# A change to a kernel

A Trainium2 kernel in Tile for eight cores. Each change is traced through the code before it is run; then its result is given, and at the end why.

## The reference

~~~python
import math
import jax, jax.numpy as jnp
from jax import lax
import numpy as np
D_MODEL = 1024
BATCH = 1
SEQ = 1024
DEPTH = 1
RWKV_HEAD = 64
D_RWKV = D_MODEL // 2
N_RWKV_HEADS = D_RWKV // RWKV_HEAD
DECAY_LORA = 64
AAA_LORA = 64
GATE_LORA = 160
LN_X_EPS = 64e-5
D_CONV = D_MODEL // 2
CONV_WIDTH = 3
N_MEM = 256
N_XHEADS = 4
XHEAD_DIM = D_MODEL // N_XHEADS
D_FF = 4 * D_MODEL
RMS_EPS = 1e-6
SPLITS = (D_RWKV, D_RWKV, D_RWKV, DECAY_LORA, AAA_LORA, GATE_LORA,
          D_CONV, D_CONV, D_CONV,
          D_MODEL, D_MODEL)
D_IN = sum(SPLITS)
RWKV_COLS = 3 * D_RWKV + DECAY_LORA + AAA_LORA + GATE_LORA
kernel_name = "hybrid_rwkv7_shortconv_xattn_block"
def rms_norm(x, g):
    xf = x.astype(jnp.float32)
    y = xf * lax.rsqrt(jnp.mean(xf * xf, axis=-1, keepdims=True) + RMS_EPS)
    return (y * g.astype(jnp.float32)).astype(x.dtype)
def token_shift(p):
    return jnp.pad(p[:, :-1], ((0, 0), (1, 0), (0, 0)))
def wkv7_scan(r, w, k, v, a, b):
    bsz, _, h, n = r.shape
    def step(state, inp):
        r_t, w_t, k_t, v_t, a_t, b_t = inp
        sa = jnp.einsum("bhvk,bhk->bhv", state, a_t)
        state = (state * w_t[:, :, None, :]
                 + sa[..., None] * b_t[:, :, None, :]
                 + v_t[..., None] * k_t[:, :, None, :])
        return state, jnp.einsum("bhvk,bhk->bhv", state, r_t)
    xs = tuple(jnp.moveaxis(t, 1, 0) for t in (r, w, k, v, a, b))
    s0 = jnp.zeros((bsz, h, n, n), jnp.float32)
    _, ys = lax.scan(step, s0, xs)
    return jnp.moveaxis(ys, 0, 1)
def rwkv7_branch(r, k, v, wd, ad, gd, w0, w_lora_w, a0, w_lora_a, w_lora_g,
                 k_k, k_a, r_k, ln_x_w, ln_x_b):
    bsz, s, _ = r.shape
    f32 = jnp.float32
    log_w = -jax.nn.softplus(-(w0 + jnp.tanh(wd) @ w_lora_w)) - 0.5
    decay = jnp.exp(-jnp.exp(log_w.astype(f32)))
    a = jax.nn.sigmoid(a0 + ad @ w_lora_a)
    g = jax.nn.sigmoid(gd) @ w_lora_g
    def heads(t):
        return t.reshape(bsz, s, N_RWKV_HEADS, RWKV_HEAD).astype(f32)
    kk = heads(k * k_k)
    kk = kk / jnp.maximum(jnp.sqrt(jnp.sum(kk * kk, axis=-1, keepdims=True)), 1e-12)
    k = k * (1.0 + (a - 1.0) * k_a)
    rh, kh, vh, ah, wh = heads(r), heads(k), heads(v), heads(a), heads(decay)
    y = wkv7_scan(rh, wh, kh, vh, -kk, kk * ah)
    mu = jnp.mean(y, axis=-1, keepdims=True)
    var = jnp.mean(jnp.square(y - mu), axis=-1, keepdims=True)
    y = (y - mu) * lax.rsqrt(var + LN_X_EPS)
    y = y.reshape(bsz, s, D_RWKV) * ln_x_w.astype(f32) + ln_x_b.astype(f32)
    bonus = jnp.sum(rh * kh * r_k.astype(f32), axis=-1, keepdims=True) * vh
    y = y + bonus.reshape(bsz, s, D_RWKV)
    return y.astype(r.dtype) * g
def short_conv_branch(bg, cg, xc, conv_w):
    u = cg * xc
    y = lax.conv_general_dilated(
        u, conv_w.astype(u.dtype), window_strides=(1,),
        padding=[(CONV_WIDTH - 1, 0)],
        dimension_numbers=("NWC", "WIO", "NWC"),
        feature_group_count=D_CONV)
    return bg * y
def memory_cross_attention(h, mem_n, w_q, w_kv, w_xo):
    bsz, s, _ = h.shape
    n_mem = mem_n.shape[1]
    q = (h @ w_q).reshape(bsz, s, N_XHEADS, XHEAD_DIM)
    k, v = jnp.split(mem_n @ w_kv, 2, axis=-1)
    k = k.reshape(bsz, n_mem, N_XHEADS, XHEAD_DIM)
    v = v.reshape(bsz, n_mem, N_XHEADS, XHEAD_DIM)
    scores = jnp.einsum("bshd,bmhd->bhsm", q, k).astype(jnp.float32) / math.sqrt(XHEAD_DIM)
    probs = jax.nn.softmax(scores, axis=-1).astype(v.dtype)
    o = jnp.einsum("bhsm,bmhd->bshd", probs, v).reshape(bsz, s, D_MODEL)
    return o @ w_xo
def setup_float32(seed: int = 0) -> dict:
    key = jax.random.key(0)
    ks = jax.random.split(key, 32)
    it = iter(range(32))
    f32 = jnp.float32
    L = DEPTH
    def nrm(shape, scale):
        return scale * jax.random.normal(ks[next(it)], shape, f32)
    def gain(shape):
        return 1.0 + 0.05 * jax.random.normal(ks[next(it)], shape, f32)
    return {
        "x": nrm((BATCH, SEQ, D_MODEL), 1.0),
        "mem": nrm((BATCH, N_MEM, D_MODEL), 1.0),
        "norm_mix": gain((L, D_MODEL)),
        "w_in": nrm((L, D_MODEL, D_IN), D_MODEL ** -0.5),
        "b_gate": nrm((L, 2 * D_MODEL), 0.01),
        "mu_shift": jax.random.uniform(ks[next(it)], (L, RWKV_COLS), f32),
        "w0": jax.random.uniform(ks[next(it)], (L, D_RWKV), f32, -6.0, -1.0),
        "w_lora_w": nrm((L, DECAY_LORA, D_RWKV), 0.1 * DECAY_LORA ** -0.5),
        "a0": nrm((L, D_RWKV), 0.1),
        "w_lora_a": nrm((L, AAA_LORA, D_RWKV), AAA_LORA ** -0.5),
        "w_lora_g": nrm((L, GATE_LORA, D_RWKV), GATE_LORA ** -0.5),
        "k_k": 0.85 + nrm((L, D_RWKV), 0.05),
        "k_a": gain((L, D_RWKV)),
        "r_k": nrm((L, N_RWKV_HEADS, RWKV_HEAD), 0.1),
        "ln_x_w": gain((L, D_RWKV)),
        "ln_x_b": nrm((L, D_RWKV), 0.01),
        "conv_w": nrm((L, CONV_WIDTH, 1, D_CONV), CONV_WIDTH ** -0.5),
        "w_proj_a": nrm((L, D_RWKV, D_MODEL), D_RWKV ** -0.5),
        "w_proj_b": nrm((L, D_CONV, D_MODEL), D_CONV ** -0.5),
        "w_out_mix": nrm((L, D_MODEL, D_MODEL), D_MODEL ** -0.5),
        "norm_xattn": gain((L, D_MODEL)),
        "norm_mem": gain((L, D_MODEL)),
        "w_q": nrm((L, D_MODEL, D_MODEL), D_MODEL ** -0.5),
        "w_kv": nrm((L, D_MODEL, 2 * D_MODEL), D_MODEL ** -0.5),
        "w_xo": nrm((L, D_MODEL, D_MODEL), D_MODEL ** -0.5),
        "norm_mlp": gain((L, D_MODEL)),
        "w_up": nrm((L, D_MODEL, D_FF), D_MODEL ** -0.5),
        "w_down": nrm((L, D_FF, D_MODEL), D_FF ** -0.5),
        "norm_final": gain((D_MODEL,)),
    }
def reference_float32(x, mem, norm_mix, w_in, b_gate, mu_shift, w0, w_lora_w, a0, w_lora_a,
              w_lora_g, k_k, k_a, r_k, ln_x_w, ln_x_b, conv_w, w_proj_a, w_proj_b,
              w_out_mix, norm_xattn, norm_mem, w_q, w_kv, w_xo, norm_mlp, w_up,
              w_down, norm_final):
    offsets = np.cumsum(SPLITS)[:-1].tolist()
    for i in range(DEPTH):
        h = rms_norm(x, norm_mix[i])
        p = h @ w_in[i]
        p_rw = p[..., :RWKV_COLS]
        p_rw = p_rw + (token_shift(p_rw) - p_rw) * mu_shift[i]
        p = jnp.concatenate([p_rw, p[..., RWKV_COLS:]], axis=-1)
        r, k, v, wd, ad, gd, cb, cc, cx, ga, gb = jnp.split(p, offsets, axis=-1)
        out_a = rwkv7_branch(r, k, v, wd, ad, gd, w0[i], w_lora_w[i], a0[i], w_lora_a[i],
                             w_lora_g[i], k_k[i], k_a[i], r_k[i], ln_x_w[i], ln_x_b[i])
        out_b = short_conv_branch(cb, cc, cx, conv_w[i])
        bg_a, bg_b = jnp.split(b_gate[i], 2)
        merged = (jax.nn.sigmoid(ga + bg_a) * (out_a @ w_proj_a[i])
                  + jax.nn.sigmoid(gb + bg_b) * (out_b @ w_proj_b[i]))
        x = x + merged @ w_out_mix[i]
        mem_n = rms_norm(mem, norm_mem[i])
        x = x + memory_cross_attention(rms_norm(x, norm_xattn[i]), mem_n,
                                       w_q[i], w_kv[i], w_xo[i])
        hm = rms_norm(x, norm_mlp[i])
        x = x + jnp.square(jax.nn.relu(hm @ w_up[i])) @ w_down[i]
    return rms_norm(x, norm_final)
_drawn_inputs = setup_float32
def setup_float32(seed=0):
    import zlib
    import numpy as np
    out = dict(_drawn_inputs(seed))
    spreads = {}
    factors = {'b_gate': 8.0,
     'w_lora_w': 8.0,
     'a0': 6.042,
     'k_k': 4.264,
     'k_a': 4.005,
     'ln_x_w': 4.198,
     'ln_x_b': 8.0,
     'norm_xattn': 8.0,
     'norm_mem': 7.587,
     'norm_mlp': 6.105}
    for name, (base, spread) in spreads.items():
        noise = np.random.default_rng([zlib.crc32(name.encode()), seed]).standard_normal(out[name].shape)
        drawn = base * np.exp(spread * noise) if base else spread * noise
        out[name] = __import__('jax').numpy.asarray(drawn.astype(out[name].dtype))
    for name, factor in factors.items():
        out[name] = (out[name] * factor).astype(out[name].dtype)
    return out
def setup_inputs():
    return {k: jnp.asarray(v).astype(jnp.bfloat16) for k, v in setup_float32(0).items()}
def reference(**inputs):
    out = reference_float32(**{k: v.astype(jnp.float32) for k, v in inputs.items()})
    return jax.tree.map(lambda v: v.astype(jnp.bfloat16), out)
~~~

## The kernel

This version passes the check below. Parts that the changes do not touch are left out, as marked.

~~~python
import math
import numpy as np
import ml_dtypes
import concourse.bass as bass
from concourse import mybir
from concourse.kernels.custom_comms.mesh import tile_mesh_allgather_device
BF = mybir.dt.bfloat16
F32 = mybir.dt.float32
F32R = mybir.dt.float32r
H = mybir.dt.float16
AF = mybir.ActivationFunctionType
OP = mybir.AluOpType
AX = mybir.AxisListType
GROUPS = [list(range(8))]
# ... lines 15 to 21 stand in the diff
    return {}
def _consts():
    s = np.arange(P)[:, None]
    t = np.arange(P)[None, :]
    blk = (s // 64 == t // 64).astype(np.float32)
    parts = [
        np.eye(P),
        blk,
        np.eye(P) - blk / 64.0,
        blk / 64.0,
# ... lines 32 to 39 stand in the diff
    V, S, G, T, SP = nc.vector, nc.scalar, nc.gpsimd, nc.tensor, nc.sync
    out = outs[0]
    cnp = _consts()
    ctab = nc.inline_tensor(cnp, name="ctab")
    ptab = nc.inline_tensor(np.array([[0, 0]] + [[1, 1]] * 7, np.float32).reshape(8, 2, 1), name="ptab")
    pid_sp = SP.partition_id()
    pid_v = V.partition_id()
    def dbg(name, ap):
        if DBG_ON:
            shp = list(ap.shape)
# ... lines 50 to 56 stand in the diff
            return ppb.tile(shape, dt, name="pf", tag="pf")
        DTS = {BF: 2, H: 2, F32: 4, F32R: 4}
        def sb(name, shape, dt=H, **kw):
            return kp.tile(shape, dt, name=name, **kw)
        def a1(name, dt=H, n=P):
            return kp.tile([P, 4, n], dt, name=name, tag="a1", bufs=24)
        def a2(name, shape=None, dt=F32):
            return kp.tile(shape or [P, 4, P], dt, name=name, tag="a2", bufs=A2)
        def f4(name, shape, dt):
            return kp.tile(shape, dt, name=name, tag="f4", bufs=4)
        def after(inst, prev):
            tc.add_manual_dep(inst.ins, prev.ins.name, mybir.DependencyInfo(mybir.DependencyClass.NoSync, mybir.DependencyReason.DATA), reason="issue order")
        xr = sb("xr", [P, 1024], BF)
        SP.dma_start(out=xr[:], in_=ins["x"][0, bass.ds(pid_sp * 128, 128), :])
        xh = sb("xh", [2, 1024], BF, tag="hn", bufs=2)
        SP.dma_start(out=xh[:], in_=ins["x"][0, bass.ds(((pid_sp + 7) & 7) * 128 + 126, 2), :])
        flag = sb("flag", [2, 1], F32)
        SP.dma_start(out=flag[:], in_=ptab[bass.ds(pid_sp, 1), :, :].rearrange("a p f -> (a p) f"))
        cst = sb("cst", [P, cnp.shape[1]])
        S.dma_start(out=cst[:, 0:128], in_=ctab[:, 0:128])
        warm = sb("warm", [1, 1], F32)
        V.memset(warm[:], 0.0)
        S.activation(warm[:], warm[:], AF.Exp)
        ident = cst[:, 0:128]
        blk1 = cst[:, 128:256]
        cent = cst[:, 256:384]
# ... lines 83 to 90 stand in the diff
                    src = ins[n][0].rearrange("(c h) n -> c (h n)", h=2)
                elif n == "conv_w":
                    src = ins[n][0].rearrange("k o (c p) -> (k o c) p", p=P)
                elif n == "mu":
                    src = ins["mu_shift"][0, 0:1792].rearrange("(c p) -> c p", p=P)
                elif n == "mu2":
# ... lines 97 to 103 stand in the diff
        prB = sb("prB", [64, P], BF)
        lw = sb("lw", [P, 512], BF)
        lg = sb("lg", [P, 2, 512], BF)
        win = ins["w_in"][0].rearrange("(k p) n -> p k n", p=P)
        hist = []
        def wdma(dst, src):
            d = SP.dma_start(out=dst, in_=src)
            if len(hist) >= NOUT:
                tc.add_manual_dep(d.ins, hist[-NOUT].ins.name, mybir.DependencyInfo(mybir.DependencyClass.Sync, mybir.DependencyReason.DATA), reason="dma queue depth")
            hist.append(d)
        def wload(src, shape):
            t = kp.tile(shape, BF, name="wb", tag="wb", bufs=NRING)
            hlf = shape[1] // 2
            wdma(t[:, 0:hlf, :], src[:, 0:hlf, :])
            wdma(t[:, hlf:, :], src[:, hlf:, :])
            return t
        w_lo = sb("wlo", [P, 8, 288], BF)
        wdma(w_lo[:], win[:, :, 1536:1824])
        SP.dma_start(out=lw[0:64, :], in_=ins["w_lora_w"][0])
# ... lines 123 to 132 stand in the diff
        memt = [mem2[:, 0, :], mem2[:, 1, :]]
        wkv = ins["w_kv"][0].rearrange("(k p) n -> p k n", p=P)
        w_kv = kp.tile([P, 8, 256], BF, name="wb", tag="wb", bufs=NRING)
        wdma(w_kv[:, :, 0:128], wkv[:, :, bass.ds(pid_sp * 128, 128)])
        wdma(w_kv[:, :, 128:256], wkv[:, :, bass.ds(pid_sp * 128 + 1024, 128)])
        w_kvk = w_kv[:, :, 0:128]
        w_kvv = w_kv[:, :, 128:256]
        w_cc = wload(win[:, :, 1824 + 512:1824 + 1024], [P, 8, 512])
        w_cx = wload(win[:, :, 1824 + 1024:1824 + 1536], [P, 8, 512])
# ... lines 142 to 144 left out
        w_pb = wload(ins["w_proj_b"][0].rearrange("(k p) n -> p k n", p=P), [P, 4, 1024])
        w_pa = wload(ins["w_proj_a"][0].rearrange("(k p) n -> p k n", p=P), [P, 4, 1024])
        def wload2(nm):
            v = ins[nm][0].rearrange("(k p) n -> p k n", p=P)
            return [wload(v[:, :, 512 * i:512 * (i + 1)], [P, 8, 512]) for i in range(2)]
        w_o = wload2("w_out_mix")
        w_q = wload2("w_q")
        w_x = wload2("w_xo")
# ... lines 153 to 159 stand in the diff
        V.tensor_copy(identr[:], ident)
        pps = ps([P, 39], BF)
        T.transpose(pps[:], prA[:], identb[0:39, 0:39])
        prm = sb("prm", [P, 39], F32)
        V.tensor_copy(prm[:], pps[:])
        hprm = sb("hprm", [P, 16], F32)
        V.tensor_scalar(out=hprm[:], in0=prm[:, 23:39], scalar1=0.5, scalar2=None, op0=OP.mult)
        omu = sb("omu", [P, 15], F32)
# ... lines 168 to 182 stand in the diff
        def bc(ap, n):
# ... lines 184 to 190 stand in the diff
            sbb = sb(name + "_sb", [rows, 1], F32)
            i1 = S.activation(ja[0:rows, :], x[:, 0:512], AF.Square, scale=1.0 / 32, accum_out=sa[:])
            i2 = V.scalar_tensor_tensor(out=jb[0:rows, :], in0=x[:, 512:1024], scalar=1.0 / 1024, in1=x[:, 512:1024], op0=OP.mult, op1=OP.mult, accum_out=sbb[:])
            if order:
# ... lines 195 to 205 stand in the diff
            rs = rms_rows(x, name, order=order)
            hn = kp.tile([P, 1024], H, name=name + "_hn", tag="hn", bufs=2)
            pa = pool([P, 4, P], H)
            pb = pool([P, 4, P], H)
            S.activation(hn[:, 0:384], x[:, 0:384], AF.Copy, scale=rs[:])
            V.tensor_scalar(out=hn[:, 384:1024], in0=x[:, 384:1024], scalar1=rs[:], scalar2=None, op0=OP.mult)
            for k in (4, 5, 6, 7, 3, 0, 1, 2):
                T.transpose((pa if k < 4 else pb)[:, k % 4, :], hn[:, k * 128:(k + 1) * 128], ident)
            V.tensor_tensor(out=dst[:, 4:8, doff:doff + P], in0=pb[:], in1=bc(gcol[:, 4:8], P), op=OP.mult)
            for k in range(2):
                S.activation(dst[:, k, doff:doff + P], pa[:, k, :], AF.Copy, scale=gcol[:, k:k + 1])
# ... lines 217 to 225 stand in the diff
        V.tensor_tensor(out=hT[:, :, 0:2], in0=phh[:], in1=bc(gmix, 2), op=OP.mult)
        def proj_tile(w, c0, mucol, dst):
            p = ps([P, 130])
            for k in range(8):
                T.matmul(p[:], w[:, k, c0:c0 + 128], hT[:, k, :], start=(k == 0), stop=(k == 7))
            q = sb("mq", [P, P], F32, tag="mq", bufs=3)
            S.activation(q[:], p[:, 1:129], AF.Copy, scale=mu[:, mucol:mucol + 1])
            V.scalar_tensor_tensor(out=dst, in0=p[:, 2:130], scalar=omu[:, mucol:mucol + 1], in1=q[:], op0=OP.mult, op1=OP.add)
# ... lines 234 to 238 left out
        for hp in range(4):
            T.matmul(pw[:, hp, :], lw[0:64, hp * 128:(hp + 1) * 128], wdad[0:64, :], start=True, stop=True)
        for hp in range(4):
            T.matmul(pa_[:, hp, :], lw[64:128, hp * 128:(hp + 1) * 128], wdad[64:128, :], start=True, stop=True)
        thw = a2("thw")
        tha = a1("tha")
        for hp in range(4):
            S.activation(thw[:, hp, :], pw[:, hp, :], AF.Tanh, scale=0.5, bias=hw0[:, hp:hp + 1])
        for hp in range(4):
            S.activation(tha[:, hp, :], pa_[:, hp, :], AF.Tanh, scale=0.5, bias=ha0[:, hp:hp + 1])
# ... lines 249 to 258 stand in the diff
                T.matmul(pn[:, 2 * hp:2 * hp + 2], sq[:, hp, :], red.rearrange("p (a b) -> p a b", b=64)[:, :, 0], start=True, stop=True)
            n8 = sb(name + "_n8", [P, 8], F32)
            V.tensor_scalar(out=n8[:], in0=pn[:], scalar1=cval, scalar2=None, op0=op)
            r8 = sb(name + "_r8", [P, 8], F32R)
            ri = G.tensor_tensor(out=r8[:], in0=n8[:], in1=mh[:], op=OP.pow)
            pe = ps([P, 4, P])
            for hh in range(8):
                par, hp = hh // 4, hh % 4
                T.matmul(pe[par * 64:par * 64 + 64, hp, :], r8[:, 2 * hp + par:2 * hp + par + 1].to_broadcast([P, 64]), identr[:], start=True, stop=True)
            return pe, ri
        pkn, kn_i = head_rsqrt(ksq, blk1, OP.max, 1e-24, "kn")
        c05 = 0.5 * math.exp(-0.5)
        lgw = a2("lgw")
        V.tensor_scalar(out=lgw[:], in0=thw[:], scalar1=-c05, scalar2=-c05, op0=OP.mult, op1=OP.add)
        gs = a2("gs")
        V.tensor_tensor_scan(out=gs[:].rearrange("p a b -> p (a b)"), data0=rst[:].rearrange("p a b -> p (a b)"), data1=lgw[:].rearrange("p a b -> p (a b)"), initial=0.0, op0=OP.mult, op1=OP.add)
# ... lines 275 to 277 left out
        V.tensor_tensor(out=gx[:, :, 1:129], in0=gs[:], in1=bc(gm[:], P), op=OP.subtract)
        V.tensor_scalar(out=gx[:, :, 0], in0=gm[:], scalar1=-1.0, scalar2=None, op0=OP.mult)
        e1 = sb("e1", [P, 4, 129], F32)
# ... lines 281 to 296 stand in the diff
                p = ps([P, 4, P])
                r0 = par * 64
                for hp in range(4):
                    T.matmul(p[:, hp, :], lh[r0:r0 + 64, hp, :], rh[r0:r0 + 64, hp, :], start=True, stop=True)
                V.tensor_tensor(out=o[:, par * 4:par * 4 + 4, :], in0=p[:], in1=mask.unsqueeze(1).to_broadcast([P, 4, P]), op=OP.mult)
            return o
        LT = amat(bb, ab, mstr, "LT")
        Xs = [[None, None], [None, None]]
        for g in range(2):
            x0t = a1("x0t")
            V.tensor_tensor(out=x0t[:], in0=LT[:, g * 4:g * 4 + 4, :], in1=mlev[0].unsqueeze(1).to_broadcast([P, 4, P]), op=OP.mult)
            V.tensor_tensor(out=x0t[:], in0=x0t[:], in1=ident.unsqueeze(1).to_broadcast([P, 4, P]), op=OP.add)
            p = ps([P, 4, P], H)
            for i in range(4):
                T.transpose(p[:, i, :], x0t[:, i, :], ident)
# ... lines 312 to 344 stand in the diff
        t32v = t32[:].rearrange("p a b -> p (a b)").rearrange("p (h n) -> p h n", h=8)
        for j in range(2):
            lo, hi = slice(j * 64, j * 64 + 32), slice(j * 64 + 32, j * 64 + 64)
            p = ps([P, 8, 32])
            for hh in range(8):
                T.matmul(p[hi, hh, :], LT[lo, hh, hi], X8[lo, hh, lo], start=True, stop=True)
# ... lines 351 to 376 left out
        kf = a1("kf")
        for hp in range(4):
            G.tensor_scalar(out=kf[:, hp, :], in0=tha[:, hp, :], scalar1=hka[:, hp:hp + 1], scalar2=ohka[:, hp:hp + 1], op0=OP.mult, op1=OP.add)
# ... lines 380 to 390 stand in the diff
        S.copy(vc[:], pv[:])
        def tmaj(src, name):
            p = ps([P, 4, P], H)
            for hp in range(4):
                T.transpose(p[:, hp, :], src[:, hp, :], ident)
            o = a1(name)
# ... lines 397 to 418 stand in the diff
        pav = ps([P, 8, 64])
        for hh in range(8):
            T.matmul(pav[:, hh, :], akT[:, hh, :], hcol(vt, hh), start=True, stop=True)
        rhs = a2("rhs", [P, 8, P], H)
        V.tensor_copy(rhs[:, :, 64:128], pav[:])
        for par in range(2):
            G.tensor_copy(rhs[:, par * 4:par * 4 + 4, 0:64], at[:, :, par * 64:par * 64 + 64])
        wu = a2("wu", [P, 8, P], H)
# ... lines 427 to 431 left out
        mn = a1("mn")
        pm = ps([P, 4, 64])
        pN = ps([P, 4, 64])
        for hh in range(8):
            par, hp = hh // 4, hh % 4
            o = slice(par * 64, par * 64 + 64)
            T.matmul(pm[o, hp, :], wu[:, hh, 0:64], hcol(bpt, hh), start=True, stop=True)
        for hh in range(8):
            par, hp = hh // 4, hh % 4
# ... lines 441 to 475 stand in the diff
        arkT = amat(kb, rb, minc, "arkT")
        r0t = a1("r0t")
        G.tensor_tensor(out=r0t[:], in0=rT[:], in1=e0[:, :, 1:129], op=OP.mult)
        pq = ps([P, 4, P])
        for hh in range(8):
# ... lines 481 to 487 stand in the diff
            o = slice(par * 64, par * 64 + 64)
            T.matmul(py[o, hp, :], wu[:, hh, 64:128], arbT[:, hh, :], start=True, stop=False)
# ... lines 490 to 495 stand in the diff
            proj_tile(w_lo, 128 + 32 * j, 13 + j, gd[:])
            tg = sb("tg%d" % j, [P, P], tag="gd", bufs=2)
            S.activation(tg[:], gd[:], AF.Tanh, scale=0.5)
            G.tensor_scalar(out=sg[:, j, :], in0=tg[:], scalar1=0.5, scalar2=0.5, op0=OP.mult, op1=OP.add)
        pg = ps([P, 4, P])
        for hp in range(4):
            for j in range(2):
                T.matmul(pg[:, hp, :], lg[:, j, hp * 128:(hp + 1) * 128], sg[:, j, :], start=(j == 0), stop=(j == 1))
# ... lines 504 to 506 left out
        G.tensor_tensor(out=rkk[:], in0=rT[:], in1=k2[:], op=OP.mult)
        G.tensor_tensor(out=rkk[:], in0=rkk[:], in1=bc(rk, P), op=OP.mult)
        pbn = ps([P, 4, P])
        T.matmul(pbn[:], blk1, rkk[:], start=True, stop=True)
        g2 = a2("g2")
        V.tensor_tensor(out=g2[:], in0=pbn[:], in1=vT[:], op=OP.mult)
        G.tensor_tensor(out=g2[:], in0=g2[:], in1=bc(lnb, P), op=OP.add)
# ... lines 514 to 519 stand in the diff
        yc = a2("yc")
        V.tensor_tensor(out=yc[:], in0=pyy[:], in1=y0[:], op=OP.add)
        ysq = a1("ysq", BF)
        S.activation(ysq[:], yc[:], AF.Square)
        pvr, _ = head_rsqrt(ysq, blkm, OP.add, 64e-5, "yn")
        yg = a2("yg")
        V.tensor_tensor(out=yg[:], in0=yc[:], in1=g1[:], op=OP.mult)
        V.tensor_tensor(out=yg[:], in0=pvr[:], in1=yg[:], op=OP.mult)
        oaT = a1("oaT")
        V.tensor_tensor(out=oaT[:], in0=yg[:], in1=g2[:], op=OP.add)
# ... lines 530 to 536 stand in the diff
        for k in range(8):
            T.matmul(p[:], w_kvk[:, k, :], mnT[:, k, :], start=(k == 0), stop=(k == 7))
        S.copy(kvsf[:, 0:256], p[:])
        p = pf([P, 2, P])
        for mt in range(2):
# ... lines 542 to 548 stand in the diff
                T.matmul(p[:, sl, :] if sl is not None else p[:], w[:, k, c0:c0 + 128], hT[:, k, off:off + n], start=(k == 0), stop=(k == 7))
        uT = sb("uT", [P, 4, 130])
        for ct in range(4):
            p = pf([P, 130])
            plain_tile(w_cc, ct * 128, 130, p, None, 0)
            ccs = sb("ccs", [P, 130], tag="mq2", bufs=2)
            S.copy(ccs[:], p[:])
            p = pf([P, 130])
# ... lines 557 to 566 left out
        G.tensor_tensor(out=cv[0][:], in0=cv[0][:], in1=cv[1][:], op=OP.add)
        G.tensor_tensor(out=cv[0][:], in0=cv[0][:], in1=cv[2][:], op=OP.add)
        obT = a1("obT")
        G.tensor_tensor(out=obT[:], in0=cv[0][:], in1=cbs[:], op=OP.mult)
# ... lines 571 to 579 left out
        for half in range(2):
# ... lines 581 to 587 left out
        for half in range(2):
# ... lines 589 to 597 left out
        def rowmm(lhs, w, xin, xout, scale):
            for half in range(2):
# ... lines 600 to 602 left out
                sl = slice(half * 512, half * 512 + 512)
# ... lines 604 to 609 left out
        for half in range(2):
# ... lines 611 to 644 left out
        for half in range(2):
# ... lines 646 to 652 left out
        x2 = f4("x2", [P, 1024], F32)
        rowmm(oT, w_x, x1, x2, 1.0)
        dbg("x2", x2[:])
        hmT = a2("hmT", [P, 8, P], H)
        norm_T(x2[:], "xm", gmlp, hmT)
        u = sb("u", [P, 32, P], BF, tag="m8")
        for q in range(8):
            p = ps([P, 4, P])
            for i in range(4):
                for k in range(8):
                    T.matmul(p[:, i, :], w_u[q][:, k, i * 128:(i + 1) * 128], hmT[:, k, :], start=(k == 0), stop=(k == 7))
# ... lines 664 to 683 stand in the diff
~~~

## The check

Each version is built for the chip and then run in the instruction-level simulator with its race detector on. The run must end, and the outputs must be finite and agree with the reference within bounds. A version can fail by a data race, a semaphore race, a deadlock, NaN or inf, wrong values, a read of memory that it has not written, or a refusal by the build. The simulator fills memory that was never written with NaN and refuses most reads of bytes that still belong to an earlier tile. Tile gives a tile its slot at its first write; tiles of one tag take their slots in the order in which the code first writes them, while other ready work may be reordered; a deadlock over slots is found when the kernel is built.

## Change 1, to the kernel above

~~~diff
--- before.py
+++ after.py
@@ -15,7 +15,7 @@
 P = 128
 DBG = None
 DBG_ON = False
-A2 = 17
+A2 = 18
 NRING = 9
 NOUT = 4
 def input_shard_spec():
@@ -32,8 +32,9 @@
         (t > s),
         (t >= s),
     ]
-    for b in (1, 2, 4, 8, 16, 32, 64):
-        parts.append(((t // b) % 2 == 1) & ((s // b) == (t // b) - 1))
+    parts.append((t % 2 == 1) & (s == t - 1))
+    for b in (2, 4, 8, 16):
+        parts.append(((s // b) % 2 == 1) & ((t // b) == (s // b) - 1))
     return np.concatenate([np.asarray(p, np.float32) for p in parts], axis=1).astype(np.float16)
 def kernel(tc, ins, outs):
     nc = tc.nc
@@ -50,7 +51,7 @@
             d = nc.dram_tensor("dbg_" + name, shp, ap.dtype)
             G.dma_start(out=d[tuple(slice(None) for _ in shp)], in_=ap)
             DBG[name] = "dbg_" + name
-    with tc.sbuf_pool(name="keep", bufs=1) as kp, tc.psum_pool(name="psa", bufs=5) as ppa, tc.psum_pool(name="psb", bufs=3) as ppb:
+    with tc.sbuf_pool(name="keep", bufs=1) as kp, tc.psum_pool(name="psa", bufs=6) as ppa, tc.psum_pool(name="psb", bufs=2) as ppb:
         def ps(shape, dt=F32):
             return ppa.tile(shape, dt, name="ps", tag="ps")
         def pf(shape, dt=F32):
@@ -83,8 +84,9 @@
         blkm = cst[:, 384:512]
         mstr = cst[:, 512:640]
         minc = cst[:, 640:768]
-        mlev = [cst[:, 768 + 128 * i:896 + 128 * i] for i in range(7)]
-        def prow_load(eng, prow, lst):
+        mlev = [cst[:, 768 + 128 * i:896 + 128 * i] for i in range(1)]
+        mlevT = [cst[:, 896 + 128 * i:1024 + 128 * i] for i in range(4)]
+        def prow_load(eng, prow, lst, order=None):
             r = 0
             for n, c in lst:
                 if n == "r_k":
@@ -97,7 +99,9 @@
                     src = ins["mu_shift"][0:1, 1696:1824]
                 else:
                     src = ins[n][0].rearrange("(c p) -> c p", p=P)
-                eng.dma_start(out=prow[r:r + c, :], in_=src)
+                d = eng.dma_start(out=prow[r:r + c, :], in_=src)
+                if order is not None:
+                    after(d, order)
                 r += c
         prA = sb("prA", [39, P], BF)
         prow_load(SP, prA, [("norm_mix", 8), ("mu", 14), ("mu2", 1), ("w0", 4), ("a0", 4), ("k_k", 4), ("k_a", 4)])
@@ -123,10 +127,6 @@
         SP.dma_start(out=lw[64:128, :], in_=ins["w_lora_a"][0])
         w_k = wload(win[:, :, 512:1024], [P, 8, 512])
         SP.dma_start(out=cst[:, 128:], in_=ctab[:, 128:])
-        G.memset(lg[0:96, 1, :], 0.0)
-        G.dma_start(out=lg[:, 0, :], in_=ins["w_lora_g"][0, 0:128, :])
-        G.dma_start(out=lg[96:128, 1, :], in_=ins["w_lora_g"][0, 128:160, :])
-        prow_load(G, prB, [("norm_mem", 8), ("conv_w", 12), ("b_gate", 16), ("r_k", 4), ("ln_x_w", 4), ("ln_x_b", 4), ("norm_xattn", 8), ("norm_mlp", 8)])
         w_r = wload(win[:, :, 0:512], [P, 8, 512])
         w_v = wload(win[:, :, 1024:1536], [P, 8, 512])
         mem2 = wload(ins["mem"][0].rearrange("(i p) n -> p i n", p=P), [P, 2, 1024])
@@ -153,7 +153,7 @@
         wup = ins["w_up"][0].rearrange("(k p) n -> p k n", p=P)
         w_u = [wload(wup[:, :, 512 * i:512 * (i + 1)], [P, 8, 512]) for i in range(8)]
         wdn = ins["w_down"][0].rearrange("(k p) n -> p k n", p=P)
-        w_d = [wload(wdn[:, 4 * i:4 * (i + 1), :], [P, 4, 1024]) for i in range(8)]
+        w_d = [[wload(wdn[:, 8 * i:8 * (i + 1), 512 * h:512 * h + 512], [P, 8, 512]) for i in range(4)] for h in range(2)]
         identb = sb("identb", [P, P], BF)
         V.tensor_copy(identb[:], ident)
         identr = sb("identr", [P, P], F32R)
@@ -168,15 +168,8 @@
         V.tensor_scalar(out=omu[:], in0=prm[:, 8:23], scalar1=-1.0, scalar2=1.0, op0=OP.mult, op1=OP.add)
         ohka = sb("ohka", [P, 4], F32)
         V.tensor_scalar(out=ohka[:], in0=prm[:, 35:39], scalar1=-0.5, scalar2=1.0, op0=OP.mult, op1=OP.add)
-        gmix, mu, kk_ = prm[:, 0:8], prm[:, 8:23], prm[:, 31:35]
+        gmix, mu, gkk = prm[:, 0:8], prm[:, 8:23], prm[:, 31:35]
         hw0, ha0, hka = hprm[:, 0:4], hprm[:, 4:8], hprm[:, 12:16]
-        ppsB = ps([P, 64], BF)
-        T.transpose(ppsB[:], prB[:], identb[0:64, 0:64])
-        prmB = sb("prmB", [P, 64], F32)
-        V.tensor_copy(prmB[:], ppsB[:])
-        hbg = sb("hbg", [P, 16], F32)
-        V.tensor_scalar(out=hbg[:], in0=prmB[:, 20:36], scalar1=0.5, scalar2=None, op0=OP.mult)
-        gmem, cw, rk, lnw, lnb, gxa, gmlp = prmB[:, 0:8], prmB[:, 8:20], prmB[:, 36:40], prmB[:, 40:44], prmB[:, 44:48], prmB[:, 48:56], prmB[:, 56:64]
         rst = sb("rst", [P, 4, P])
         V.memset(rst[:], 1.0)
         V.memset(rst[:, :, 0:1], 0.0)
@@ -184,7 +177,7 @@
             return ap.unsqueeze(2).to_broadcast([P, ap.shape[1], n])
         mh = sb("mh", [P, 8], F32)
         V.memset(mh[:], -0.5)
-        def rms_rows(x, name, rows=P, extra=None, order=None):
+        def rms_rows(x, name, rows=P, order=None):
             ja = kp.tile([P, 512], BF, name="ja", tag="ja", bufs=1)
             jb = kp.tile([P, 512], BF, name="jb", tag="jb", bufs=1)
             sa = sb(name + "_sa", [rows, 1], F32)
@@ -195,11 +188,9 @@
                 after(i1, order[0])
                 after(i2, order[1])
             ms = sb(name + "_ms", [rows, 1], F32)
-            G.tensor_scalar(out=ms[:], in0=sa[:], scalar1=sbb[:], scalar2=1e-6, op0=OP.add, op1=OP.add)
+            V.tensor_scalar(out=ms[:], in0=sa[:], scalar1=sbb[:], scalar2=1e-6, op0=OP.add, op1=OP.add)
             rs = sb(name + "_rs", [rows, 1], F32)
             G.tensor_tensor(out=rs[:], in0=ms[:], in1=mh[0:rows, 0:1], op=OP.pow)
-            if extra is not None:
-                G.tensor_tensor(out=rs[:], in0=rs[:], in1=extra, op=OP.mult)
             return rs
         def norm_T(x, name, gcol, dst, doff=0, pool=None, order=None):
             pool = pool or ps
@@ -217,9 +208,19 @@
             V.tensor_tensor(out=dst[:, 2:4, doff:doff + P], in0=pa[:, 2:4, :], in1=bc(gcol[:, 2:4], P), op=OP.mult)
         hT = sb("hT", [P, 8, 130])
         norm_T(xr[:], "x", gmix, hT, doff=2)
-        rsh = rms_rows(xh[:], "xh", rows=2, extra=flag[:])
+        jh = kp.tile([2, 1024], BF, name="jh", tag="hn", bufs=2)
+        msh = sb("msh", [2, 1], F32)
+        S.activation(jh[:], xh[:], AF.Square, scale=1.0 / 32, accum_out=msh[:])
+        G.tensor_scalar(out=msh[:], in0=msh[:], scalar1=1e-6, scalar2=None, op0=OP.add)
+        rsh = sb("rsh", [2, 1], F32)
+        G.tensor_tensor(out=rsh[:], in0=msh[:], in1=mh[0:2, 0:1], op=OP.pow)
+        G.tensor_tensor(out=rsh[:], in0=rsh[:], in1=flag[:], op=OP.mult)
         hnh = kp.tile([2, 1024], H, name="hnh", tag="hn", bufs=2)
-        V.tensor_scalar(out=hnh[:], in0=xh[:], scalar1=rsh[:], scalar2=None, op0=OP.mult)
+        g_i = G.tensor_scalar(out=hnh[:], in0=xh[:], scalar1=rsh[:], scalar2=None, op0=OP.mult)
+        after(G.memset(lg[0:96, 1, :], 0.0), g_i)
+        after(G.dma_start(out=lg[:, 0, :], in_=ins["w_lora_g"][0, 0:128, :]), g_i)
+        after(G.dma_start(out=lg[96:128, 1, :], in_=ins["w_lora_g"][0, 128:160, :]), g_i)
+        prow_load(G, prB, [("norm_mem", 8), ("conv_w", 12), ("b_gate", 16), ("r_k", 4), ("ln_x_w", 4), ("ln_x_b", 4), ("norm_xattn", 8), ("norm_mlp", 8)], order=g_i)
         phh = ps([P, 8, 2], H)
         for k in range(8):
             T.transpose(phh[:, k, :], hnh[:, k * 128:(k + 1) * 128], ident[0:2, 0:2])
@@ -249,10 +250,9 @@
         kT = a1("kT")
         for hp in range(4):
             proj_tile(w_k, hp * 128, 4 + hp, kT[:, hp, :])
-        kx = a1("kx")
-        V.tensor_tensor(out=kx[:], in0=kT[:], in1=bc(kk_, P), op=OP.mult)
         ksq = a1("ksq", BF)
-        V.tensor_tensor(out=ksq[:], in0=kx[:], in1=kx[:], op=OP.mult)
+        for hp in range(4):
+            S.activation(ksq[:, hp, :], kT[:, hp, :], AF.Square, scale=gkk[:, hp:hp + 1])
         def head_rsqrt(sq, red, op, cval, name):
             pn = ps([P, 8])
             for hp in range(4):
@@ -281,16 +281,22 @@
         S.activation(e1[:], gx[:], AF.Exp)
         ei = a2("ei")
         ei_i = S.activation(ei[:], gx[:, :, 1:129], AF.Exp, scale=-1.0)
+        kx = a1("kx")
+        V.tensor_tensor(out=kx[:], in0=kT[:], in1=bc(gkk, P), op=OP.mult)
+        kxe = a2("kxe")
+        V.tensor_tensor(out=kxe[:], in0=kx[:], in1=e1[:, :, 0:128], op=OP.mult)
         asg = a1("asg")
         V.tensor_scalar(out=asg[:], in0=tha[:], scalar1=0.5, scalar2=0.5, op0=OP.mult, op1=OP.add)
-        kk = a1("kk")
-        V.tensor_tensor(out=kk[:], in0=pkn[:], in1=kx[:], op=OP.mult)
-        bT = a1("bT")
-        V.tensor_tensor(out=bT[:], in0=kk[:], in1=asg[:], op=OP.mult)
+        kxa = a1("kxa")
+        V.tensor_tensor(out=kxa[:], in0=kx[:], in1=asg[:], op=OP.mult)
+        kxi = a2("kxi")
+        V.tensor_tensor(out=kxi[:], in0=kxa[:], in1=ei[:], op=OP.mult)
         ab = a2("ab", dt=F32R)
-        V.scalar_tensor_tensor(out=ab[:], in0=kk[:], scalar=-1.0, in1=e1[:, :, 0:128], op0=OP.mult, op1=OP.mult)
+        V.scalar_tensor_tensor(out=ab[:], in0=pkn[:], scalar=-1.0, in1=kxe[:], op0=OP.mult, op1=OP.mult)
         bb = a2("bb", dt=F32R)
-        bb_i = V.tensor_tensor(out=bb[:], in0=bT[:], in1=ei[:], op=OP.mult)
+        bb_i = V.tensor_tensor(out=bb[:], in0=pkn[:], in1=kxi[:], op=OP.mult)
+        rn = a2("rn")
+        S.copy(rn[:], pkn[:])
         def amat(lh, rh, mask, name):
             o = a2(name, [P, 8, P], H)
             for par in range(2):
@@ -312,33 +318,29 @@
             x0 = a1("x0")
             (V.tensor_copy if g == 0 else S.copy)(x0[:], p[:])
             Xs[g] = [x0, x0t]
-        mT = []
-        for lv in range(1, 5):
-            m = a2("mT%d" % lv, [P, 8, P], H)
-            (G if lv in (2, 4) else V).tensor_tensor(out=m[:], in0=LT[:], in1=mlev[lv].unsqueeze(1).to_broadcast([P, 8, P]), op=OP.mult)
-            mT.append(m)
         X8 = a2("X8", [P, 8, P], H)
         XT8 = a2("XT8", [P, 8, P], H)
         for lv in range(4):
+            msk = mlevT[lv].unsqueeze(1).to_broadcast([P, 4, P])
             for g in range(2):
-                cp = V.tensor_copy if g == 0 else S.copy
                 x, xt = Xs[g]
                 p = ps([P, 4, P])
                 for i in range(4):
-                    T.matmul(p[:, i, :], mT[lv][:, g * 4 + i, :], x[:, i, :], start=True, stop=False)
-                    T.matmul(p[:, i, :], ident, ident, start=False, stop=True)
+                    T.matmul(p[:, i, :], LT[:, g * 4 + i, :], x[:, i, :], start=True, stop=True)
                 t1 = a1("t1")
-                cp(t1[:], p[:])
+                V.tensor_tensor(out=t1[:], in0=p[:], in1=msk, op=OP.mult)
                 p1 = ps([P, 4, P])
                 for i in range(4):
-                    T.matmul(p1[:, i, :], xt[:, i, :], t1[:, i, :], start=True, stop=True)
+                    T.matmul(p1[:, i, :], ident, x[:, i, :], start=True, stop=False)
+                    T.matmul(p1[:, i, :], xt[:, i, :], t1[:, i, :], start=False, stop=True)
                 xn = a1("xn")[:] if lv < 3 else X8[:, g * 4:g * 4 + 4, :]
-                cp(xn, p1[:])
+                S.copy(xn, p1[:])
                 p2 = ps([P, 4, P])
                 for i in range(4):
-                    T.matmul(p2[:, i, :], t1[:, i, :], xt[:, i, :], start=True, stop=True)
+                    T.matmul(p2[:, i, :], ident, xt[:, i, :], start=True, stop=False)
+                    T.matmul(p2[:, i, :], t1[:, i, :], xt[:, i, :], start=False, stop=True)
                 xtn = a1("xtn")[:] if lv < 3 else XT8[:, g * 4:g * 4 + 4, :]
-                cp(xtn, p2[:])
+                (V.tensor_copy if g == 0 else S.copy)(xtn, p2[:])
                 Xs[g] = [xn, xtn]
         t32 = a1("t32", n=64)
         cps = (V.tensor_copy, S.copy)
@@ -380,11 +382,23 @@
         k2 = a1("k2")
         G.tensor_tensor(out=k2[:], in0=kT[:], in1=kf[:], op=OP.mult)
         kb = a2("kb", dt=F32R)
-        V.tensor_tensor(out=kb[:], in0=k2[:], in1=ei[:], op=OP.mult)
-        akT = amat(kb, ab, mstr, "akT")
-        vT = a1("vT")
-        for hp in range(4):
-            proj_tile(w_v, hp * 128, 8 + hp, vT[:, hp, :])
+        G.tensor_tensor(out=kb[:], in0=k2[:], in1=ei[:], op=OP.mult)
+        kk = a1("kk")
+        G.tensor_tensor(out=kk[:], in0=kx[:], in1=rn[:], op=OP.mult)
+        def proj4(w, mucol, name, pool):
+            raw = kp.tile([P, 4, 130], H, name=name + "r", tag="praw", bufs=2)
+            for hp in range(4):
+                p = pool([P, 130])
+                for k in range(8):
+                    T.matmul(p[:], w[:, k, hp * 128:hp * 128 + 128], hT[:, k, :], start=(k == 0), stop=(k == 7))
+                S.copy(raw[:, hp, :], p[:])
+            o = a1(name)
+            d = a1(name + "d")
+            G.tensor_tensor(out=d[:], in0=raw[:, :, 1:129], in1=raw[:, :, 2:130], op=OP.subtract)
+            G.tensor_tensor(out=d[:], in0=d[:], in1=bc(mu[:, mucol:mucol + 4], P), op=OP.mult)
+            G.tensor_tensor(out=o[:], in0=d[:], in1=raw[:, :, 2:130], op=OP.add)
+            return o
+        vT = proj4(w_v, 8, "vT", pf)
         vc = a1("vc")
         pv = ps([P, 4, P])
         T.matmul(pv[:], cent, vT[:], start=True, stop=True)
@@ -397,22 +411,28 @@
             S.copy(o[:], p[:])
             return o
         vt = tmaj(vc, "vt")
+        akT = amat(kb, ab, mstr, "akT")
         e0 = sb("e0", [P, 4, 129])
         after(G.memset(e0[:, :, 0:1], 1.0), kn_i)
         S.activation(e0[:, :, 1:129], gs[:], AF.Exp)
+        a0t = a1("a0t")
+        G.tensor_tensor(out=a0t[:], in0=kk[:], in1=e0[:, :, 0:128], op=OP.mult)
+        at = tmaj(a0t, "at")
         ef = a1("ef")
-        V.tensor_tensor(out=ef[:], in0=ei[:], in1=e1[:, :, 128:129].to_broadcast([P, 4, P]), op=OP.mult)
+        G.tensor_tensor(out=ef[:], in0=ei[:], in1=e1[:, :, 128:129].to_broadcast([P, 4, P]), op=OP.mult)
         epc = sb("epc", [P, 4], F32)
         S.activation(epc[:], gs[:, :, 127], AF.Exp)
-        a0t = a1("a0t")
-        V.scalar_tensor_tensor(out=a0t[:], in0=kk[:], scalar=-1.0, in1=e0[:, :, 0:128], op0=OP.mult, op1=OP.mult)
-        at = tmaj(a0t, "at")
         bp = a1("bp")
-        G.tensor_tensor(out=bp[:], in0=bT[:], in1=ef[:], op=OP.mult)
+        G.tensor_tensor(out=bp[:], in0=kk[:], in1=asg[:], op=OP.mult)
+        G.tensor_tensor(out=bp[:], in0=bp[:], in1=ef[:], op=OP.mult)
         bpt = tmaj(bp, "bpt")
         kp_ = a1("kp_")
         G.tensor_tensor(out=kp_[:], in0=k2[:], in1=ef[:], op=OP.mult)
         kpt = tmaj(kp_, "kpt")
+        dg = a1("dg", n=64)
+        i64 = sb("i64", [P, 64])
+        G.tensor_tensor(out=i64[:], in0=ident[:, 0:64], in1=ident[:, 64:128], op=OP.add)
+        G.tensor_tensor(out=dg[:], in0=i64[:].unsqueeze(1).to_broadcast([P, 4, 64]), in1=bc(epc[:], 64), op=OP.mult)
         def hcol(tl, hh):
             par, hp = hh // 4, hh % 4
             return tl[:, hp, par * 64:par * 64 + 64]
@@ -441,35 +461,11 @@
             o = slice(par * 64, par * 64 + 64)
             T.matmul(pN[o, hp, :], hcol(bpt, hh), wu[:, hh, 64:128], start=True, stop=False)
             T.matmul(pN[o, hp, :], hcol(kpt, hh), hcol(vt, hh), start=False, stop=True)
-        dg = a1("dg", n=64)
-        i64 = sb("i64", [P, 64])
-        G.tensor_tensor(out=i64[:], in0=ident[:, 0:64], in1=ident[:, 64:128], op=OP.add)
-        G.tensor_tensor(out=dg[:], in0=i64[:].unsqueeze(1).to_broadcast([P, 4, 64]), in1=bc(epc[:], 64), op=OP.mult)
-        V.tensor_tensor(out=mn[:, :, 0:64], in0=pm[:], in1=dg[:], op=OP.add)
-        S.copy(mn[:, :, 64:128], pN[:])
+        mn_v = V.tensor_tensor(out=mn[:, :, 0:64], in0=dg[:], in1=pm[:], op=OP.subtract)
+        mn_i = S.copy(mn[:, :, 64:128], pN[:])
         mnall = sb("mnall", [P, 8, 512], tag="m8")
         tile_mesh_allgather_device(tc, mnall[:], mn[:].rearrange("p a b -> p (a b)"), "R p f -> S p R f", replica_groups=GROUPS)
-        mbd = sb("mbd", [P, 7, 4, P])
-        after(G.memset(mbd[:], 0.0), kn_i)
-        tall = f4("tall", [P, 8, 4, 64], H)
-        after(G.memset(tall[:, 0, :, :], 0.0), kn_i)
-        tbd = a1("tbd")
-        after(G.memset(tbd[:], 0.0), kn_i)
-        mnv = mnall[:].rearrange("p c (a b) -> p c a b", a=4)
-        V.tensor_copy(mbd[0:64, :, :, 0:64], mnv[0:64, 0:7, :, 0:64])
-        S.copy(mbd[64:128, :, :, 64:128], mnv[64:128, 0:7, :, 0:64])
-        V.tensor_copy(tall[:, 1, :, :], mnv[:, 0, :, 64:128])
-        for c in range(1, 7):
-            p = ps([P, 4, 64])
-            for hp in range(4):
-                T.matmul(p[:, hp, :], mbd[:, c, hp, :], tall[:, c, hp, :], start=True, stop=True)
-            V.tensor_tensor(out=tall[:, c + 1, :, :], in0=p[:], in1=mnv[:, c, :, 64:128], op=OP.add)
-        for par in range(2):
-            o = slice(par * 64, par * 64 + 64)
-            V.tensor_copy(tbd[o, :, par * 64:par * 64 + 64], tall[o, bass.ds(pid_v, 1), :, :].rearrange("p a b c -> p (a b) c"))
-        rT = a1("rT")
-        for hp in range(4):
-            proj_tile(w_r, hp * 128, hp, rT[:, hp, :])
+        rT = proj4(w_r, 0, "rT", pf)
         rb = a2("rb", dt=F32R)
         G.tensor_tensor(out=rb[:], in0=rT[:], in1=e1[:, :, 1:129], op=OP.mult)
         arbT = amat(bb, rb, minc, "arbT")
@@ -481,7 +477,7 @@
             par, hp = hh // 4, hh % 4
             T.matmul(pq[par * 64:par * 64 + 64, hp, :], wu[:, hh, 0:64], arbT[:, hh, :], start=True, stop=True)
         qT = a1("qT")
-        V.tensor_tensor(out=qT[:], in0=pq[:], in1=r0t[:], op=OP.add)
+        V.tensor_tensor(out=qT[:], in0=r0t[:], in1=pq[:], op=OP.subtract)
         py = ps([P, 4, P])
         for hh in range(8):
             par, hp = hh // 4, hh % 4
@@ -490,6 +486,13 @@
             T.matmul(py[o, hp, :], hcol(vt, hh), arkT[:, hh, :], start=False, stop=True)
         y0 = a2("y0")
         S.copy(y0[:], py[:])
+        ppsB = ps([P, 64], BF)
+        T.transpose(ppsB[:], prB[:], identb[0:64, 0:64])
+        prmB = sb("prmB", [P, 64], F32)
+        after(V.tensor_copy(prmB[:], ppsB[:]), bb_i)
+        hbg = sb("hbg", [P, 16], F32)
+        V.tensor_scalar(out=hbg[:], in0=prmB[:, 20:36], scalar1=0.5, scalar2=None, op0=OP.mult)
+        gmem, cw, rk, lnw, lnb, gxa, gmlp = prmB[:, 0:8], prmB[:, 8:20], prmB[:, 36:40], prmB[:, 40:44], prmB[:, 44:48], prmB[:, 48:56], prmB[:, 56:64]
         sg = sb("sg", [P, 2, P])
         for j in range(2):
             gd = sb("gd%d" % j, [P, P], tag="gd", bufs=2)
@@ -514,6 +517,27 @@
         G.tensor_tensor(out=g2[:], in0=g2[:], in1=gT[:], op=OP.mult)
         g1 = a1("g1")
         G.tensor_tensor(out=g1[:], in0=gT[:], in1=bc(lnw, P), op=OP.mult)
+        tall = f4("tall", [P, 8, 4, 64], H)
+        after(G.memset(tall[:, 0, :, :], 0.0), kn_i)
+        tbd = a1("tbd")
+        after(G.memset(tbd[:], 0.0), kn_i)
+        mnv = mnall[:].rearrange("p c (a b) -> p c a b", a=4)
+        V.tensor_copy(tall[:, 1, :, :], mnv[:, 0, :, 64:128])
+        for c in range(1, 7):
+            for par in range(2):
+                o = slice(par * 64, par * 64 + 64)
+                p = ps([P, 4, 64])
+                for hp in range(4):
+                    if par == 1:
+                        T.matmul(p[o, hp, :], ident[o, o], mnv[o, c, hp, 64:128], start=True, stop=False)
+                    T.matmul(p[o, hp, :], mnv[o, c, hp, 0:64], tall[o, c, hp, :], start=(par == 0), stop=True)
+                if par == 0:
+                    V.tensor_tensor(out=tall[o, c + 1, :, :], in0=p[o, :, :], in1=mnv[o, c, :, 64:128], op=OP.add)
+                else:
+                    S.copy(tall[o, c + 1, :, :], p[o, :, :])
+        for par in range(2):
+            o = slice(par * 64, par * 64 + 64)
+            V.tensor_copy(tbd[o, :, par * 64:par * 64 + 64], tall[o, bass.ds(pid_v, 1), :, :].rearrange("p a b c -> p (a b) c"))
         pyy = ps([P, 4, P])
         for hp in range(4):
             T.matmul(pyy[:, hp, :], tbd[:, hp, :], qT[:, hp, :], start=True, stop=True)
@@ -530,7 +554,7 @@
         dbg("oaT", oaT[:])
         mnT = f4("mnT", [P, 8, 256], H)
         for i in range(2):
-            norm_T(memt[i], "m%d" % i, gmem, mnT, doff=i * 128, pool=pf, order=(ei_i, bb_i))
+            norm_T(memt[i], "m%d" % i, gmem, mnT, doff=i * 128, pool=pf, order=(mn_i, mn_v))
         kvs = a1("kvs")
         kvsf = kvs[:].rearrange("p a b -> p (a b)")
         p = pf([P, 256])
@@ -542,7 +566,7 @@
             for k in range(8):
                 T.matmul(p[:, mt, :], mnT[:, k, mt * 128:(mt + 1) * 128], w_kvv[:, k, :], start=(k == 0), stop=(k == 7))
         S.copy(kvs[:, 2:4, :], p[:])
-        kva = sb("kva", [P, 8, 512])
+        kva = sb("kva", [P, 8, 512], tag="kva")
         tile_mesh_allgather_device(tc, kva[:], kvsf, "R p f -> S p R f", replica_groups=GROUPS)
         def plain_tile(w, c0, n, p, sl, off):
             for k in range(8):
@@ -664,20 +688,40 @@
             ur = a1("ur")
             S.activation(ur[:], p[:], AF.Relu)
             V.tensor_tensor(out=u[:, q * 4:q * 4 + 4, :], in0=ur[:], in1=ur[:], op=OP.mult)
+        gfin = a2("gfin", [P, 1024], BF)
+        G.dma_start(out=gfin[:], in_=ins["norm_final"][:].partition_broadcast(P))
         x3 = f4("x3", [P, 1024], F32)
-        pd = [ps([P, 512]), ps([P, 512])]
-        for f in range(32):
-            for half in range(2):
-                T.matmul(pd[half][:], u[:, f, :], w_d[f // 4][:, f % 4, half * 512:half * 512 + 512], start=(f == 0), stop=(f == 31))
+        sf = sb("sf", [P, 2], F32)
+        pay0 = kp.tile([P, 512], BF, name="pay0", tag="ja", bufs=1)
+        pay1 = kp.tile([P, 514], BF, name="pay1")
+        outv = out[0].rearrange("(r p) f -> p r f", p=P)
+        rsf = sb("rsf", [P, 1], F32)
         for half in range(2):
             sl = slice(half * 512, half * 512 + 512)
-            V.tensor_tensor(out=x3[:, sl], in0=pd[half][:], in1=x2[:, sl], op=OP.add)
-        rs = rms_rows(x3[:], "xf")
-        gfin = a2("gfin", [P, 1024], BF)
-        G.dma_start(out=gfin[:], in_=ins["norm_final"][:].partition_broadcast(P))
-        of = a2("of", [P, 1024], BF)
-        V.scalar_tensor_tensor(out=of[:], in0=x3[:], scalar=rs[:], in1=gfin[:], op0=OP.mult, op1=OP.mult)
-        for half in range(2):
-            oall = kp.tile([P, 8, 512], BF, name="wb", tag="wb", bufs=NRING)
-            tile_mesh_allgather_device(tc, oall[:], of[:, half * 512:half * 512 + 512], "R p f -> S p R f", replica_groups=GROUPS)
-            SP.dma_start(out=out[0].rearrange("(r p) f -> p r f", p=P)[:, :, half * 512:half * 512 + 512], in_=oall[:])
+            p = ps([P, 512])
+            for f in range(32):
+                T.matmul(p[:], u[:, f, :], w_d[half][f // 8][:, f % 8, :], start=(f == 0), stop=(f == 31))
+            V.tensor_tensor(out=x3[:, sl], in0=p[:], in1=x2[:, sl], op=OP.add)
+            jz = a1("jz")
+            S.activation(jz[:].rearrange("p a b -> p (a b)"), x3[:, sl], AF.Square, scale=1.0 / 32, accum_out=sf[:, half:half + 1])
+            if half == 0:
+                V.tensor_tensor(out=pay0[:], in0=x3[:, sl], in1=gfin[:, sl], op=OP.mult)
+                oall0 = kp.tile([P, 8, 512], BF, name="wb", tag="wb", bufs=NRING)
+                tile_mesh_allgather_device(tc, oall0[:], pay0[:], "R p f -> S p R f", replica_groups=GROUPS)
+            else:
+                V.tensor_scalar(out=sf[:, 0:1], in0=sf[:, 0:1], scalar1=sf[:, 1:2], scalar2=1e-6, op0=OP.add, op1=OP.add)
+                G.tensor_tensor(out=rsf[:], in0=sf[:, 0:1], in1=mh[:, 0:1], op=OP.pow)
+                V.scalar_tensor_tensor(out=pay1[:, 0:512], in0=x3[:, sl], scalar=rsf[:], in1=gfin[:, sl], op0=OP.mult, op1=OP.mult)
+                V.tensor_copy(pay1[:, 512:514].bitcast(F32), rsf[:])
+                oall1 = kp.tile([P, 8, 514], BF, name="oall1", tag="kva")
+                tile_mesh_allgather_device(tc, oall1[:], pay1[:], "R p f -> S p R f", replica_groups=GROUPS)
+        SP.dma_start(out=outv[:, :, 512:1024], in_=oall1[:, :, 0:512])
+        on = kp.tile([P, 8, 512], BF, name="wb", tag="wb", bufs=NRING)
+        for q in range(2):
+            for r in range(4 * q, 4 * q + 4):
+                rsv = oall1[:, r, 512:514].bitcast(F32)
+                if r % 4 != 3:
+                    V.tensor_scalar(out=on[:, r, :], in0=oall0[:, r, :], scalar1=rsv, scalar2=None, op0=OP.mult)
+                else:
+                    S.activation(on[:, r, :], oall0[:, r, :], AF.Copy, scale=rsv)
+            SP.dma_start(out=outv[:, 4 * q:4 * q + 4, 0:512], in_=on[:, 4 * q:4 * q + 4, :])
~~~

### Trace

**Step 1. Inventory, in diff order.**
- `A2` 17 to 18. The mask table drops to one `mlev` column block plus four transposed `mlevT`.
- PSUM: `psa` 6, `psb` 2, still 8 banks.
- `prow_load` gains `order`. The `lg` and `prB` loads move behind `g_i` on GpSimd.
- `w_d` becomes two halves of four [P,8,512] ring tiles. The `prmB` block moves after `y0`.
- `rms_rows` loses `extra`. The halo norm is inlined with `jh` (tag `hn`).
- `ksq` from ScalarE; `kxe`, `kxi`, `rn` replace `bT`; `kk` is made later on GpSimd.
- The level loop masks `t1` instead of `LT`. `proj4` makes `vT` and `rT` (tag `praw`).
- `a0t` changes sign; `mn` and `qT` subtract.
- `mbd` goes; the chunk scan runs per 64-partition half and moves later.
- The tail becomes two gathers, `oall0` (`wb`) and `oall1` (tag `kva`, 514 columns).

**Step 2. Mask columns.** Six earlier parts end at column 768, `mlev[0]` is 768:896, and `mlevT[3]` is 1280:1408. There are 6+1+4 = 11 parts, or 1408 columns. The indices fit, and `cst` takes its width from `cnp.shape[1]`.

**Step 3. Is the level algebra the same?** `T.matmul(p[:, i, :], LT[...], x[...])` gives L·X, with the row on the partition. `mlevT` keeps odd row block and the preceding even column block. X is block-diagonal at size b: 2 at `lv` 0 (after `mlev[0]`), 16 at `lv` 3. In a kept block only L_oe·X_ee contributes, which is the old M·X. Then `p1` = X + X·t1 and `p2` = Xᵀ + t1ᵀ·Xᵀ, equal to the old results with the identity moved outside. Each slice `i` closes its start/stop pair before the next start, so the cleared written-bits of the bank hurt no open sum. Same values.

**Step 4. Can the `hn` tag hang?** Two slots: `xh`, then the `hn` of `x`, then `jh`, then `hnh`. The write of `jh` reads `xh`, so `jh` must take the other slot, freed by the transposes of `hn`. The write of `hnh` also reads `xh`, and it can take the slot of `jh`, whose only access is the activation. Would strict rotation hand `jh` the slot of `xh`? The old third tile, `hnh`, would then also have landed on `xh` while reading it, and that version builds, so any free slot serves. No cycle.

**Step 5. Halo values.** `scale=1.0 / 32` squared over 1024 columns gives the mean in `msh`; epsilon, power and flag follow on GpSimd, all in SBUF. `g_i` precedes the `lg` memset and loads on the same queue, and none of those feeds `g_i`.

**Step 6. Moved `prmB`.** Printed readers: `gmem` in `mnT`, `rk`, `lnb`, `lnw`, then `gmlp`. All lie after the new definition. The early reader of `kk_` now uses `gkk` from `prm`. The hidden lines before `y0` cannot be checked.

**Step 7. Signs and operands.** `a0t` positive makes `wu[:, :, 0:64]` negated; its two printed readers are `pm` and `pq`, compensated by `dg - pm` and `r0t - pq`. `ab` keeps `scalar=-1.0`. `ab` and `bb` each have one PSUM input. GpSimd reads `rn`, the SBUF copy, and never `pkn`, as required by the Trainium skill's PSUM page, which gives GpSimd no access. `dg` is written before `mn_v`.

**Step 8. `proj4`.** `raw[:, :, 1:129]` is the previous token and `2:130` the current one; (prev − cur)·mu + cur equals the old mix. Columns `mu[:, 8:12]` and `mu[:, 0:4]` match `8 + hp` and `hp`. One `pf` bank is held at a time.

**Step 9. Tags and space.** `norm_T` with `pool=pf` holds `pa` and `pb`: exactly two banks, so `bufs=2` suffices. The `pf` users in hidden lines cannot be counted. In `a2`, four masks leave and `kxe`, `kxi`, `rn` enter, with one slot more. Additions are 2048 (`a2`), 2080 (`praw`), 1028 (`pay1`) and 32 (`kva`) bytes; removals are 7168 (`mbd`) and 512 (`cst`). Space falls. `a1` live tiles near `mn` include `k2`, `vT`, `vt`, `at`, `bpt`, `kpt`, `dg`, well under 24.

**Step 10. Chunk scan.** At c=1, par 0: K and M are 64 at partitions 0, and V adds N into `tall[0:64, 2]`. Par 1: `ident[o, o]` is the 64×64 identity, opens the group with N, then M·state closes it, and `S.copy` reads only `p[o]`. At c=3 the same writes reach index 4; c=6 writes index 7. Do two row tiles meet in one bank? Each par calls `ps` anew, so they use separate banks. Index 0 is the memset, and the `pid_v` read depends on all writes. The off-diagonal half of `tbd` is zeroed before the copies.

**Step 11. Norm order.** `order=(mn_i, mn_v)` pairs ScalarE with ScalarE and VectorE with VectorE, both earlier in the code. `mem2` stays in its ring slot longer, but `w_k`, `w_r`, `w_v`, needed before `mn`, are among the first loads of nine slots. No loop.

**Step 12. Tail.** `w_d[half][f // 8][:, f % 8, :]`: f=0 is tile 0 row 0, f=17 tile 2 row 1, f=31 tile 3 row 7. Correct. `sf` receives both halves before the sum. `oall0` and `on` take ring slots freed by weights; `oall1` takes `kva` after attention. The bitcast offset is r·1028 + 1024 bytes, a multiple of 4, and column pair 512:514 was written before the gather. The rows of rank r are scaled by that rank's own `rsv`. The extra bf16 rounding is a fraction of a percent.

**Step 13. Could the payload trip a finiteness test?** The low half of an fp32 viewed as bf16 can look like NaN. `V.tensor_copy` writes it as F32, compute reads it as F32, and the output takes only `0:512`. Only the gather moves it under a bf16 name, as a plain copy; whether the simulator examines copies that way is not shown.

**Step 14. Weighing.** No printed line gives a fault. The riskiest new access is the bitcast `rsv` through `oall1`, closed by the write to `pay1[:, 512:514]` before the gather. Residual doubt lies in hidden `pf` users with two banks and in the bit payload. The forecast is a pass.

Verdict before the run: it passes the check (chance of passing: 80 in 100).

### Result

The version produced NaN or inf.

~~~text
concourse.bass_interp.WorkerFailure: Worker process crashed during simulation: 3 (exit code 1), 4 (exit code 1)
Worker 3 raised bass_rust.NonfiniteError: pay1_2250 has 1 nan elements, 0.0015199416342412452%
(The other workers' errors are in this exception's `raised`, and on stderr.)
~~~

## Trying a fix

Step 13 found it. `pay1` holds 128 × 514 = 65792 bf16 elements, and one is worker 3's 0.00152%. A low half of `rsf` in `512:514` forms a NaN pattern. The repair sends finite bf16 leading and remainder parts, summed in F32 after the gather.

~~~diff
--- before.py
+++ after.py
@@ -713,12 +713,15 @@
                 G.tensor_tensor(out=rsf[:], in0=sf[:, 0:1], in1=mh[:, 0:1], op=OP.pow)
                 V.scalar_tensor_tensor(out=pay1[:, 0:512], in0=x3[:, sl], scalar=rsf[:], in1=gfin[:, sl], op0=OP.mult, op1=OP.mult)
-                V.tensor_copy(pay1[:, 512:514].bitcast(F32), rsf[:])
+                V.tensor_copy(pay1[:, 512:513], rsf[:])
+                V.tensor_tensor(out=pay1[:, 513:514], in0=rsf[:], in1=pay1[:, 512:513], op=OP.subtract)
                 oall1 = kp.tile([P, 8, 514], BF, name="oall1", tag="kva")
                 tile_mesh_allgather_device(tc, oall1[:], pay1[:], "R p f -> S p R f", replica_groups=GROUPS)
         SP.dma_start(out=outv[:, :, 512:1024], in_=oall1[:, :, 0:512])
+        rsall = sb("rsall", [P, 8], F32)
+        V.tensor_tensor(out=rsall[:], in0=oall1[:, :, 512], in1=oall1[:, :, 513], op=OP.add)
         on = kp.tile([P, 8, 512], BF, name="wb", tag="wb", bufs=NRING)
         for q in range(2):
             for r in range(4 * q, 4 * q + 4):
-                rsv = oall1[:, r, 512:514].bitcast(F32)
+                rsv = rsall[:, r:r + 1]
                 if r % 4 != 3:
                     V.tensor_scalar(out=on[:, r, :], in0=oall0[:, r, :], scalar1=rsv, scalar2=None, op0=OP.mult)
~~~

Both trailing columns are now ordinary finite bf16 values, and their F32 sum keeps about sixteen bits of the factor, far finer than the bf16 output. `rsall` adds 32 bytes per partition, against a net saving in the change. The remaining risk is a fault in the lines after the gather, such as the `kva` reuse or the 514-column transfer, which the crash may have hidden. Chance of passing: 86 in 100.

The patched version was refused by the build.

~~~text
(Matmult: I-421)Source Kernel "test_kernel:timed_kernel"File "kernel.py",line 267 [INTERNAL_ERROR] [NCC_IXCG864] ISA check failed - Please open a support ticket at https:/issues/new. You may also be able to obtain more information using the 'XLA_IR_DEBUG' and 'XLA_HLO_DEBUG' environment variables.
~~~

### A second try, on top of the first

The run stopped in the build, so it does not test the first try; the `pay1` cause is neither refuted nor confirmed, and another fault shows. Counted from the diff's hunk at 250, line 267 is the `pe` matmul of `head_rsqrt`, an F32R product: one `r8` column broadcast to 64 with step 0, against `identr`, into partitions `par * 64`. Neither change nor patch edits that line. The message names no rule; that F32R with this broadcast and output tile breaks one, perhaps through shifted tile addresses, is likely, not shown. The repair must spread the same values without F32R. A leading and a remainder BF part, summed by two matmuls over `identb`, keep range and precision. Both `head_rsqrt` calls use the line, so both are mended.

~~~diff
--- before.py
+++ after.py
@@ -260,10 +260,15 @@
             n8 = sb(name + "_n8", [P, 8], F32)
             V.tensor_scalar(out=n8[:], in0=pn[:], scalar1=cval, scalar2=None, op0=op)
-            r8 = sb(name + "_r8", [P, 8], F32R)
+            r8 = sb(name + "_r8", [P, 8], F32)
             ri = G.tensor_tensor(out=r8[:], in0=n8[:], in1=mh[:], op=OP.pow)
+            rh8 = sb(name + "_rh8", [P, 8], BF)
+            V.tensor_copy(rh8[:], r8[:])
+            rl8 = sb(name + "_rl8", [P, 8], BF)
+            V.tensor_tensor(out=rl8[:], in0=r8[:], in1=rh8[:], op=OP.subtract)
             pe = ps([P, 4, P])
             for hh in range(8):
                 par, hp = hh // 4, hh % 4
-                T.matmul(pe[par * 64:par * 64 + 64, hp, :], r8[:, 2 * hp + par:2 * hp + par + 1].to_broadcast([P, 64]), identr[:], start=True, stop=True)
+                T.matmul(pe[par * 64:par * 64 + 64, hp, :], rh8[:, 2 * hp + par:2 * hp + par + 1].to_broadcast([P, 64]), identb[:], start=True, stop=False)
+                T.matmul(pe[par * 64:par * 64 + 64, hp, :], rl8[:, 2 * hp + par:2 * hp + par + 1].to_broadcast([P, 64]), identb[:], start=False, stop=True)
             return pe, ri
         pkn, kn_i = head_rsqrt(ksq, blk1, OP.max, 1e-24, "kn")
~~~

The refused F32R instruction no longer exists, and BF operands carry the same exponent range, about sixteen bits together. Each `hp` slice closes its sum before the next start in its quadrants. Four small tiles add about 128 bytes per partition. The weight against it: the broken rule is inferred, the F32R matmuls of `amat` remain and could be refused next, and the tail after the gather is still unproved. Chance of passing: 57 in 100.

The patched version passed the check.

The run confirms both hunks together, in the simulator only; the patched version was not run on a chip. The `pay1` hunk cures the NaN and gives up an exact fp32 `rsf`. The `head_rsqrt` hunk is unproven: that F32R broadcast line stands in the passing kernel, which speaks against a rule broken by its form, and "shifted tile addresses" is a guess. It doubles those matmuls and leaves `identr` without a printed reader.

## Why change 1 failed

The check's search for NaN goes by the dtype of the view through which an operand is read, and the gather reads `pay1[:]` with no bitcast, as bf16, so every element it sends must be finite when it is read as bf16. That a plain copy is enough to set off the search is inferred: no printed line but the gather reads `pay1`. Before the change the tail sent `of`, which held only computed bf16 values, so no raw bits travelled.

On a chip (not run) only the checker objects: the gather would carry the bytes, `rsv` reads them back as F32, and the output takes only `0:512`.

No rule can be given for the build's refusal. The named line is the same in the kernel that passes and in the version of change 1, which got as far as the simulator, and neither the change nor the first try edits it. Replacing it was followed by a pass, which shows that the replacement builds, not that the line was at fault.

The trace in hindsight. Step 13 reached the place and left it open: "whether the simulator examines copies that way is not shown". Step 14 then forecast a pass and called the access closed by "the write to `pay1[:, 512:514]` before the gather". That line settles only that the bytes are written; it says nothing of their value under bf16, the dtype of the view that the gather reads.

The printed code gave enough to go further. `pay1` is `BF` and enters the gather whole as `pay1[:]`, and the check lists NaN or inf as a failure beside its demand for finite outputs. The step said the low half "can look like NaN" without counting: 254 bit patterns in 65536, 128 rows and eight cores give about four NaNs expected in all, if the bits are random. A NaN somewhere was close to certain, so the pass rested wholly on the copy not being examined.

The space figures of step 9, recounted, hold. Step 11 is wrong in one detail: it counts `w_r` among the weights needed before `mn`, but the only printed reader, `proj4(w_r, 0, "rT", pf)`, stands after `mn_i`. `w_r` is still loaded before `mem2`, so this slip had no part in the failure.

The trace could not have foreseen the build's refusal from the printed lines. The patched version shows no further fault in the doubts that step 14 left, the hidden `pf` users among them.

To carry over. When a change packs fp32 bits into a bf16 tile by `bitcast` and sends it under the bf16 name, count the bit patterns that read as NaN or inf and the elements sent. The simulator here rejected such a tile though of its last two columns only the bytes mattered.
